# A change to a kernel

A Trainium2 kernel in Tile. Each change is traced through the code before it is run; then its result is given, and at the end why.

## The inputs

From the reference program:

~~~python
D_MODEL = 2048
BATCH = 1
SEQ = 512
DEPTH = 1
CHUNK = 64
Q_BLOCK = 128
EPS = 1e-6
A_HEADS = 8
A_HEAD_DIM = 64
A_V_DIM = 2 * A_HEAD_DIM
A_WIDTH = A_HEADS * A_V_DIM
QK_COLS = A_HEADS * 2 * A_HEAD_DIM
G_GROUPS = 8
G_CHUNK = 128
G_GROUP_DIM = 128
G_WIDTH = G_GROUPS * G_GROUP_DIM
N_BRANCHES = 2
IN_COLS = 2 * QK_COLS + A_WIDTH + 2 * G_WIDTH + N_BRANCHES * D_MODEL
SPLITS = [QK_COLS, 2 * QK_COLS, 2 * QK_COLS + A_WIDTH, 2 * QK_COLS + A_WIDTH + 2 * G_WIDTH]
P_HEADS = 8
P_NKEYS = 128
P_NEXPERTS = P_NKEYS * P_NKEYS
P_KEY_DIM = 256
P_HALF = P_KEY_DIM // 2
P_TOPK = 16
P_TOKEN_BLOCK = 128
kernel_name = "hybrid_diffattn_gmlp_peer_block"
_first_inputs = setup_inputs
_narrow_inputs = setup_inputs
~~~

The reference program's inputs, by name, type and shape:

~~~text
x: float32 [1, 512, 2048]
attn_norm: float32 [1, 2048]
w_in: float32 [1, 2048, 9216]
diff_lambda: float32 [1, 4, 64]
diff_subln: float32 [1, 128]
gmlp_norm: float32 [1, 1024]
gmlp_ws: float32 [1, 8, 128, 128]
gmlp_bs: float32 [1, 8, 128]
w_branch_a: float32 [1, 1024, 2048]
w_branch_b: float32 [1, 1024, 2048]
w_out: float32 [1, 2048, 2048]
ffn_norm: float32 [1, 2048]
peer_wq: float32 [1, 2048, 2048]
peer_subkeys: float32 [1, 2, 128, 128]
peer_u: float32 [1, 16384, 2048]
peer_v: float32 [1, 16384, 2048]
final_norm: float32 [2048]
~~~

## The kernel

This version passes the check below. Parts that the changes do not touch are left out, as marked.

~~~python
import math
from contextlib import ExitStack
import concourse.bass as bass
import concourse.tile as tile
from concourse import mybir
from concourse.masks import make_identity
F32 = mybir.dt.float32
BF16 = mybir.dt.bfloat16
F32R = mybir.dt.float32r
I32 = mybir.dt.int32
U32 = mybir.dt.uint32
AF = mybir.ActivationFunctionType
OP = mybir.AluOpType
AX = mybir.AxisListType
PSUM = bass.MemoryType.PSUM
DRAM = bass.MemoryType.DRAM
P = 128
D = 2048
T = 512
NT = T // P
KT = D // P
EPS = 1e-6
HEADS = 8
GROUPS = 8
TOPK = 16
NEXP = 16384
NE = NEXP // P
LAM_INIT = 0.8 - 0.6 * math.exp(0.0)
NEG = -3.0e38
NS = 1
TD = T - NS * P
SLOTS = HEADS * TOPK
VG = 8
GSTEP = 2
GCH = 16
NCH = TD // GCH
EARLY = 3
Q0, K0, Z0, G0 = 0, 8, 16, 24
V_NAT, Z_NAT, O_NAT = 0, 2, 4
def hybrid_block(ctx, tc, x, attn_norm, w_in, diff_lambda, diff_subln, gmlp_norm, wsT, gmlp_bs,
                 w_ab, w_nat, ffn_norm, w_q, skT, uT, u_emb, v_emb, v_tiles, final_norm, out):
    nc = tc.nc
    mm = nc.tensor.matmul
    const = ctx.enter_context(tc.tile_pool(name="const", bufs=1))
    dram = ctx.enter_context(tc.tile_pool(name="dram", bufs=1, space=DRAM))
    small = ctx.enter_context(tc.tile_pool(name="small", bufs=2))
    ident = const.tile([P, P], F32, name="ident")
    make_identity(nc, ident)
    mhalf = const.tile([P, 1], F32, name="mhalf")
    nc.gpsimd.memset(mhalf, -0.5)
    subln = const.tile([P, 1], F32, name="subln")
    nc.gpsimd.dma_start(subln, diff_subln)
    gmn = const.tile([P, GROUPS], F32, name="gmn")
    nc.gpsimd.dma_start(gmn, gmlp_norm)
    iota_i = const.tile([P, P], I32, name="iota_i")
    nc.gpsimd.iota(iota_i, pattern=[[1, P]], base=0, channel_multiplier=0)
    iota_f = const.tile([P, P], F32, name="iota_f")
    nc.vector.tensor_copy(iota_f, iota_i)
    x1_d = dram.tile([T, D], F32, name="x1_d")
    ga_d = dram.tile([NE // 2, P, 2, TD], F32, name="ga_d")
    g_d = dram.tile([NCH, P, NE, GCH], F32, name="g_d")
    def rsqrt(ss, n, scale, name, meanwhile=None):
        v = small.tile([P, n], F32, name=name + "v")
        y = small.tile([P, n], F32, name=name + "y")
        t = small.tile([P, n], F32, name=name + "t")
        nc.vector.tensor_scalar(v, ss, scale, EPS, op0=OP.mult, op1=OP.add)
        nc.gpsimd.tensor_tensor(y, v, mhalf.to_broadcast([P, n]), op=OP.pow)
        if meanwhile is not None:
            meanwhile()
        nc.vector.tensor_mul(t, y, y)
        nc.vector.tensor_mul(t, t, v)
        nc.vector.tensor_scalar(t, t, -0.5, 1.5, op0=OP.mult, op1=OP.add)
        nc.vector.tensor_mul(y, y, t)
        return y
    queued = mybir.DependencyInfo(mybir.DependencyClass.NoSync, mybir.DependencyReason.DATA)
    def split_low(low, full, high):
        return nc.vector.tensor_tensor(low, full, high.bitcast(F32), op=OP.subtract)
    def bcast_rows(ap, n):
        return bass.AP(tensor=ap.tensor, offset=ap.offset, ap=[[0, P], [1, n]])
    wp = ctx.enter_context(tc.tile_pool(name="wp", bufs=3))
    main = ExitStack()
    hp = main.enter_context(tc.tile_pool(name="hp", bufs=1, side="right"))
    pt_pool = main.enter_context(tc.tile_pool(name="pt", bufs=2, space=PSUM))
    pp_pool = main.enter_context(tc.tile_pool(name="pp", bufs=3, space=PSUM))
    def pp_tile(name="pp"):
        return pp_pool.tile([P, T], F32, tag="pp", name=name)
    def pt_tile(name="pt"):
        return pt_pool.tile([P, NT, P], F32, tag="pt", name=name)
    def load_split_ap(src, shape):
        raw = wp.tile(shape, F32, tag="raw", name="raw", bufs=4)
        nc.sync.dma_start(raw, src)
        hi = wp.tile(shape, F32R, tag="wh", name="wh")
        nc.scalar.copy(hi, raw)
        lo = wp.tile(shape, F32R, tag="wl", name="wl")
        split_low(lo, raw, hi)
        return hi, lo
    def load_split(src, half):
        return load_split_ap(src[half], [P, 8, P])
    def mm3(ps, hi, lo, xh, xl, k0, first, last, c0=0, c1=T):
        for k in range(8):
            mm(ps, hi[:, k, :], xh[:, k0 + k, c0:c1], start=first and k == 0, stop=False)
            mm(ps, hi[:, k, :], xl[:, k0 + k, c0:c1], start=False, stop=False)
            got = mm(ps, lo[:, k, :], xh[:, k0 + k, c0:c1], start=False, stop=last and k == 7)
        return got
    last_mm = [None]
    def project(src, xh, xl, name="pp", cuts=1):
        ps = pp_tile(name)
        ws = [load_split(src, half) for half in range(2)]
        n = T // cuts
        for c in range(0, T, n):
            for half in range(2):
                last_mm[0] = mm3(ps[:, c:c + n], *ws[half], xh, xl, 8 * half, half == 0, half == 1,
                                 c, c + n)
        return ps
    def project_rows(chunk, xh, xl, banks):
        for kk in range(KT // 2):
            hi, lo = load_split_ap(w_nat[chunk][kk], [P, 2, 512])
            for tb in range(NT):
                ts = slice(tb * P, (tb + 1) * P)
                for j in range(2):
                    k = 2 * kk + j
                    mm(banks[tb], xh[:, k, ts], hi[:, j, :], start=k == 0, stop=False)
                    mm(banks[tb], xh[:, k, ts], lo[:, j, :], start=False, stop=False)
                    mm(banks[tb], xl[:, k, ts], hi[:, j, :], start=False, stop=k == KT - 1)
    def transpose4(src, after=None):
        pt = pt_tile()
        for j in range(NT):
            got = nc.tensor.transpose(pt[:, j, :], src[:, j * P:(j + 1) * P], ident)
            if after is not None:
                tc.add_manual_dep(got.ins, after.ins.name, queued, reason="behind the next projection")
        return pt
    def row_scale(scr, src):
        ss = small.tile([P, 1], F32, name="ss")
        nc.scalar.activation(scr, src, AF.Square, accum_out=ss)
        return rsqrt(ss, 1, 1.0 / D, "nr")
    def square_sum(pool, ss, src):
        scr = pool.tile([P, 512], BF16, name="sqs")
        nc.scalar.activation(scr, src, AF.Square, accum_out=ss)
    def norm_columns(hn, src, r, gain, tb, xh, xl):
        for q in range(KT // 4):
            qs = slice(q * 512, (q + 1) * 512)
            nc.vector.scalar_tensor_tensor(hn[:, qs], src[:, qs], r, gain[:, qs],
                                           op0=OP.mult, op1=OP.mult)
            pt = transpose4(hn[:, qs])
            sl = (slice(None), slice(4 * q, 4 * q + 4), slice(tb * P, (tb + 1) * P))
            nc.scalar.copy(xh[sl], pt)
            split_low(xl[sl], pt, xh[sl])
    hH = hp.tile([P, KT, T], F32R, tag="hH", name="hH")
    hL = hp.tile([P, KT, T], F32R, tag="hL", name="hL")
    with tc.tile_pool(name="pre", bufs=2) as pre:
        gain = pre.tile([P, D], F32, name="gain", bufs=1)
        xs = [pre.tile([P, D], F32, name="xt", bufs=NT) for tb in range(NT)]
        nc.sync.dma_start(xs[0], x[0:P, :])
        nc.scalar.dma_start(gain, bcast_rows(attn_norm, D))
        for tb in range(1, NT):
            nc.sync.dma_start(xs[tb], x[tb * P:(tb + 1) * P, :])
        for tb in range(NT):
            hn = pre.tile([P, D], F32, name="hn")
# ... lines 159 to 161 left out
    def branch_tiles(i):
        abp = ab.enter_context(tc.tile_pool(name=f"abp{i}", bufs=1, side="right"))
        abH.append(abp.tile([P, 8, T], F32R, name=f"abH{i}"))
        abL.append(abp.tile([P, 8, T], F32R, name=f"abL{i}"))
    branch_tiles(0)
    with tc.tile_pool(name="att", bufs=2) as att, tc.tile_pool(name="att1", bufs=1) as att1, \
            tc.tile_pool(name="pS", bufs=1, space=PSUM) as pS_pool:
        dist_i = att1.tile([P, T], I32, name="dist_i")
        nc.gpsimd.iota(dist_i, pattern=[[-1, T]], base=T - P, channel_multiplier=1)
        dist = att1.tile([P, T], F32, name="dist")
# ... lines 172 to 174 left out
        dl = att1.tile([P, 4, 64], F32, name="dl")
        nc.gpsimd.dma_start(dl.rearrange("p a b -> p (a b)"), bcast_rows(diff_lambda, 256))
        lp = att1.tile([P, 2, 64], F32, name="lp")
        nc.vector.tensor_mul(lp, dl[:, 0::2, :], dl[:, 1::2, :])
        ls = att1.tile([P, 2], F32, name="ls")
        nc.vector.tensor_reduce(ls, lp, axis=AX.X, op=OP.add)
        le = att1.tile([P, 2], F32, name="le")
        nc.scalar.activation(le, ls, AF.Exp)
        nlam = att1.tile([P, 1], F32, name="nlam")
        nc.vector.tensor_sub(nlam, le[:, 1:2], le[:, 0:1])
        nc.vector.tensor_scalar(nlam, nlam, LAM_INIT, None, op0=OP.subtract)
        def attention_block(h, qb, qT, kT, vN, po):
# ... lines 187 to 190 left out
            pS = pS_pool.tile([P, 2, T], F32, tag="pS", name="pS")
# ... lines 192 to 195 left out
            s = att.tile([P, 2, T], F32, name="s")
# ... lines 197 to 199 left out
            nb = small.tile([P, 2], F32, name="nb")
            nc.vector.tensor_reduce(nb, s[:, :, :kv], axis=AX.X, op=OP.max)
            nc.vector.tensor_scalar(nb, nb, -0.125, None, op0=OP.mult)
            zs = small.tile([P, 2], F32, name="zs")
# ... lines 204 to 206 left out
            rz = small.tile([P, 2], F32, name="rz")
# ... lines 208 to 215 left out
            aT = att.tile([P, NT, P], F32, name="aT")
# ... lines 217 to 219 left out
        def attention_tail(h, po, after=None):
            o = att.tile([P, NT, P], F32, name="o")
            nc.scalar.copy(o, po)
            sq = att.tile([P, NT, P], F32, name="sq", bufs=1)
            nc.vector.tensor_mul(sq, o, o)
            ms = small.tile([P, NT], F32, name="ms")
# ... lines 226 to 229 left out
            oT = att.tile([P, T], F32, name="oT")
# ... lines 231 to 235 left out
        for h in range(HEADS):
            heads = []
            for base in (Q0, K0):
# ... lines 239 to 241 left out
                hi = att.tile([P, T], F32R, tag=f"h{base}", name=f"h{base}")
                nc.scalar.copy(hi, ps)
                lo = att.tile([P, T], F32R, tag=f"l{base}", name=f"l{base}")
# ... lines 245 to 247 left out
            if h % 4 == 0:
                vN = att1.tile([P, NT, 4 * P], F32, name="vN")
                pS = pS_pool.tile([P, 2, T], F32, tag="pS", name="pv")
                banks = [pp_tile("pv"), pp_tile("pv"), pS[:, 0, :], pS[:, 1, :]]
# ... lines 252 to 254 left out
            po = pS_pool.tile([P, NT, P], F32, tag="po", name="po")
# ... lines 256 to 260 left out
    with tc.tile_pool(name="gm", bufs=2, reuse_waits="tile") as gm, \
            tc.tile_pool(name="gm1", bufs=1, reuse_waits="tile") as gm1, \
            tc.tile_pool(name="pn", bufs=3, reuse_waits="tile", space=PSUM) as pn_pool:
        ws = gm1.tile([P, GROUPS, P], F32, name="ws")
# ... lines 265 to 267 left out
        bs = gm1.tile([P, GROUPS, P], F32, name="bs")
        nc.gpsimd.dma_start(bs.rearrange("p a b -> p (a b)"), bcast_rows(gmlp_bs, GROUPS * P))
        vv = gm1.tile([P, NT, GROUPS * P], F32, name="vv")
        ssq = gm1.tile([P, NT, 2], F32, name="vsq")
        for c in range(2):
            cs = slice(512 * c, 512 * c + 512)
            banks = [pp_tile("vv") if tb % 2 else pn_pool.tile([P, T], F32, name="pn") for tb in range(NT)]
# ... lines 275 to 278 left out
        ss = small.tile([P, NT], F32, name="vss")
        nc.vector.tensor_reduce(ss, ssq, axis=AX.X, op=OP.add)
# ... lines 281 to 283 left out
        for g in range(GROUPS):
            ps = project(w_in[Z0 + g], hH, hL, "uu")
            ut = gm.tile([P, T], F32, tag="zt", name="ut")
# ... lines 287 to 290 left out
            ob = gm.tile([P, NT, P], F32, name="ob")
# ... lines 292 to 299 left out
    mgp = mid.enter_context(tc.tile_pool(name="mgp", bufs=1, reuse_waits="tile"))
    mT = mgp.tile([P, KT, T], F32, name="mT")
    with tc.tile_pool(name="gt", bufs=2, reuse_waits="tile") as gt:
        for n in range(KT):
            for br in range(2):
                pg = project(w_in[G0 + KT * br + n], hH, hL, "gate")
                sg = gt.tile([P, T], F32, name="sg")
# ... lines 307 to 316 left out
    mH = hp.tile([P, KT, T], F32R, tag="hH", name="mH")
    mL = hp.tile([P, KT, T], F32R, tag="hL", name="mL")
# ... lines 319 to 322 left out
    sparse = ExitStack()
    spp = sparse.enter_context(tc.tile_pool(name="spp", bufs=1, reuse_waits="tile", side="right"))
    with tc.tile_pool(name="res", bufs=1, reuse_waits="tile") as res, \
            tc.tile_pool(name="res2", bufs=2, reuse_waits="tile") as res2, \
            tc.tile_pool(name="pn", bufs=3, reuse_waits="tile", space=PSUM) as pn_pool:
        x1 = res.tile([P, NT, D], F32, name="x1")
        ssq = res.tile([P, NT, 4], F32, name="ssq")
        nc.sync.dma_start(x1, x.rearrange("(b p) d -> p b d", p=P))
        gain = res.tile([P, D], F32, name="gain2")
        nc.gpsimd.dma_start(gain, bcast_rows(ffn_norm, D))
        for c in range(4):
            cs = slice(512 * c, 512 * c + 512)
            banks = [pp_tile("wo") if tb % 2 else pn_pool.tile([P, T], F32, name="pn") for tb in range(NT)]
# ... lines 336 to 339 left out
        ss = small.tile([P, NT], F32, name="x1s")
        nc.vector.tensor_reduce(ss, ssq, axis=AX.X, op=OP.add)
        rows = rsqrt(ss, NT, 1.0 / D, "xr")
        h2H = hp.tile([P, KT, T], F32R, tag="hH", name="h2H")
        h2L = hp.tile([P, KT, T], F32R, tag="hL", name="h2L")
        for tb in range(NT):
            nc.gpsimd.dma_start(x1_d[tb * P:(tb + 1) * P, :], x1[:, tb, :])
            hn = (spp if tb < NS else res2).tile([P, D], F32, name=f"hn2{tb < NS}")
# ... lines 348 to 350 left out
    keep = ctx.enter_context(tc.tile_pool(name="keep", bufs=1, reuse_waits="tile"))
    gat = ctx.enter_context(tc.tile_pool(name="gat", bufs=3, reuse_waits="tile"))
    slot_e = keep.tile([P, SLOTS], I32, name="slot_e")
    slot_g = keep.tile([P, SLOTS], F32, name="slot_g")
    slot_a = keep.tile([P, SLOTS], F32, name="slot_a")
    gap = ctx.enter_context(tc.tile_pool(name="gap", bufs=2, reuse_waits="tile"))
    gb_stack, rt = ExitStack(), ExitStack()
    gbp = gb_stack.enter_context(tc.tile_pool(name="gbp", bufs=2, reuse_waits="tile"))
    rtp = rt.enter_context(tc.tile_pool(name="rtp", bufs=1, reuse_waits="tile"))
    pg_pool = main.enter_context(tc.tile_pool(name="pg", bufs=3, reuse_waits="tile", space=PSUM))
    sk = rtp.tile([P, 2, P], F32, name="sk")
    nc.gpsimd.dma_start(sk, skT)
    score = [rtp.tile([P, 2 * HEADS, P], F32, name=f"score{tb}") for tb in range(EARLY, NT)]
    def lists(tb):
        k = tb % EARLY
        return (rtp.tile([P, 2 * HEADS, TOPK], F32, tag=f"tv{k}", name=f"tv{tb}"),
                rtp.tile([P, 2 * HEADS, TOPK], U32, tag=f"ti{k}", name=f"ti{tb}"),
                rtp.tile([P, HEADS, TOPK], F32, tag=f"cv{k}", name=f"cv{tb}"),
                rtp.tile([P, HEADS, TOPK], U32, tag=f"ci{k}", name=f"ci{tb}"))
    def top16(val, idx, src, scr):
        nc.vector.max(val[:, 0:8], src)
        nc.vector.max_index(idx[:, 0:8], val[:, 0:8], src)
        nc.vector.match_replace(scr, val[:, 0:8], src, NEG)
        nc.vector.max(val[:, 8:16], scr)
        nc.vector.max_index(idx[:, 8:16], val[:, 8:16], scr)
    def top_keys(tb, n, src):
        tv, ti = top[tb][:2]
        scr = rtp.tile([P, P], F32, name="tscr", bufs=2)
        top16(tv[:, n, :], ti[:, n, :], src, scr)
    def top_pairs(tb, h):
        tv, _, cv, ci = top[tb]
        cand = rtp.tile([P, TOPK, TOPK], F32, name="cand")
        nc.vector.tensor_tensor(
            cand, tv[:, 2 * h, :].unsqueeze(2).to_broadcast([P, TOPK, TOPK]),
            tv[:, 2 * h + 1, :].unsqueeze(1).to_broadcast([P, TOPK, TOPK]), op=OP.add)
        scr = rtp.tile([P, TOPK * TOPK], F32, name="cscr")
        top16(cv[:, h, :], ci[:, h, :], cand.rearrange("p a b -> p (a b)"), scr)
    feed = [(uT[i][half], [P, 8, P]) for i in range(NE) for half in range(2)]
    feed += [(v_tiles[g0 + e][q], [P, 2, 512])
             for g0 in range(0, NE // 2, VG // 2) for q in range(4) for e in range(VG // 2)]
    raws, halves = [], []
    def weights(k):
        while len(raws) < min(k + 7, len(feed)):
            src, shape = feed[len(raws)]
            raws.append(wp.tile(shape, F32, tag="raw", name="raw", bufs=4))
            nc.sync.dma_start(raws[-1], src)
            if len(halves) < min(k + 3, len(raws)):
                split_next()
        while len(halves) < min(k + 3, len(raws)):
            split_next()
        return halves[k][:2]
    def split_next():
        src, shape = raws[len(halves)], feed[len(halves)][1]
        hi = wp.tile(shape, F32R, tag="wh", name="wh")
        nc.scalar.copy(hi, src)
        lo = wp.tile(shape, F32R, tag="wl", name="wl")
        halves.append((hi, lo, split_low(lo, src, hi)))
    top = {tb: lists(tb) for tb in range(EARLY)}
    for n in range(2 * HEADS):
        ps = project(w_q[n], h2H, h2L, "wq", 2 if n == 0 else 1)
        qt = rtp.tile([P, T], F32, name="qt", bufs=2)
        nc.scalar.copy(qt, ps)
        pt = pt_tile("psc")
        for tb in range(NT):
            mm(pt[:, tb, :], qt[:, tb * P:(tb + 1) * P], sk[:, n % 2, :], start=True, stop=True)
        for tb in range(EARLY, NT):
# ... lines 417 to 419 left out
        for tb in range(EARLY):
# ... lines 421 to 423 left out
    state = {}
    def route(tb):
# ... lines 426 to 434 left out
        gate = slot_g.rearrange("p (h k) -> p h k", h=HEADS) if tb < NS else \
            rtp.tile([P, HEADS, TOPK], F32, name="gate")
# ... lines 437 to 439 left out
        gs = small.tile([P, HEADS], F32, name="gs")
        nc.vector.tensor_reduce(gs, gate, axis=AX.X, op=OP.add)
        nc.vector.reciprocal(gs, gs)
        nc.vector.tensor_mul(gate, gate, gs.unsqueeze(2).to_broadcast([P, HEADS, TOPK]))
        tif = rtp.tile([P, 2 * HEADS, TOPK], F32, name="tif")
# ... lines 445 to 448 left out
        for p in range(2):
            ru = rtp.tile([P, P], U32, name="ru")
# ... lines 451 to 454 left out
            rf = rtp.tile([P, HEADS, TOPK], F32, name="rf")
            nc.vector.tensor_copy(rf.rearrange("p a b -> p (a b)"), ru)
            sel = rtp.tile([P, HEADS, TOPK], F32, name=f"sel{p}")
            for hh in range(0, HEADS, 2):
                hs = slice(hh, hh + 2)
                oh = rtp.tile([P, 2, TOPK, TOPK], F32, name="oh")
# ... lines 461 to 470 left out
        if tb < NS:
            ef = rtp.tile([P, SLOTS], F32, name="ef")
            nc.vector.scalar_tensor_tensor(ef, cols[0], float(P), cols[1], op0=OP.mult, op1=OP.add)
            nc.vector.tensor_copy(slot_e, ef)
            state[tb] = True
            return
        pt = pt_tile("prt")
        for j, t in enumerate(cols + [gate.rearrange("p a b -> p (a b)")]):
            nc.tensor.transpose(pt[:, j, :], t, ident)
        idx = gbp.tile([P, 2, P], F32, name="idx")
        nc.vector.tensor_copy(idx, pt[:, 0:2, :])
        high = gbp.tile([P, P], F32R, name="high")
        nc.scalar.copy(high, pt[:, 2, :])
        low = gbp.tile([P, P], F32R, name="low")
        split_low(low, pt[:, 2, :], high)
        yield 1.0
        state[tb] = (idx, high.bitcast(F32), low.bitcast(F32))
    built = []
    def gate_ones(td):
        idx, high, low = state[NS + td // P]
        ts = slice(td % P, td % P + GSTEP)
        hot = []
        for p in range(2):
            o = gbp.tile([P, GSTEP, P], BF16 if p else F32R, name=f"o{p}", bufs=3 - p)
            nc.vector.tensor_tensor(
                o, iota_f.unsqueeze(1).to_broadcast([P, GSTEP, P]),
                idx[:, p, ts].unsqueeze(2).to_broadcast([P, GSTEP, P]), op=OP.is_equal)
            hot.append(o)
        return {"td": td, "parts": (high[:, ts], low[:, ts]), "hot": hot}
    def gate_scale(g):
        g["og"] = gbp.tile([P, GSTEP, 2, P], F32R, name="og")
        for j in range(GSTEP):
            for i in range(2):
                nc.scalar.mul(g["og"][:, j, i, :], g["hot"][1][:, j, :], g["parts"][i][:, j:j + 1])
    def gate_matmul(g):
        g["pg"] = pg_pool.tile([P, GSTEP, 2 * P], F32, name="pgt")
        for j in range(GSTEP):
            mm(g["pg"][:, j, :], g["hot"][0][:, j, :], g["og"][:, j, :, :].rearrange("p a b -> p (a b)"),
               start=True, stop=True)
    def gate_high(g):
        at = g["td"] % GCH
        if at == 0:
            built.append(gbp.tile([P, NE, GCH], F32, tag="gs", name="gs", bufs=2))
        g["to"] = built[-1][:, :, at:at + GSTEP].rearrange("p a t -> p t a")
        nc.scalar.copy(g["to"], g["pg"][:, :, :P])
    def gate_low(g):
        nc.vector.tensor_tensor(g["to"], g["to"], g["pg"][:, :, P:], op=OP.add)
    def gates():
        line = [None] * 4
        td, full = 0, None
        while td < TD or any(line) or full is not None:
            if full is not None:
                nc.scalar.dma_start(g_d[full], built[full])
                full = None
            if line[3]:
                gate_low(line[3])
                if line[3]["td"] % GCH == GCH - GSTEP:
                    full = line[3]["td"] // GCH
            if line[2]:
                gate_high(line[2])
            if line[1]:
                gate_matmul(line[1])
            if line[0]:
                gate_scale(line[0])
            now = None
            if td < TD and NS + td // P in state:
                now = gate_ones(td)
                td += GSTEP
            line = [now] + line[:3]
            yield
    def routes():
        for tb in range(NT):
            yield from route(tb)
    paced = mybir.DependencyInfo(mybir.DependencyClass.Sync, mybir.DependencyReason.DATA)
    def spread(i, first, last, total):
        return max(0, min(total, (i + 1 - first) * total // (last - first)))
    def gather(table, s):
        g = gat.tile([P, D], F32, tag="gat", name="gat")
        got = nc.gpsimd.indirect_dma_start(
            out=g, out_offset=None, in_=table,
            in_offset=bass.IndirectOffsetOnAxis(ap=slot_e[:, s:s + 1], axis=0))
        tc.add_manual_dep(got.ins, halves[-1][2].ins.name, paced,
                          reason="row sets spread over the dense products")
        return g
    rgen, ggen = routes(), gates()
    credit, fetched, dotted, rows = 0.0, 0, 0, {}
    ordered = ExitStack()
    ordered.enter_context(tc.manual_schedule())
    def finish(i, ps):
        ga = gap.tile([P, TD], F32, name="ga")
        nc.scalar.activation(ga, ps, AF.Gelu)
        nc.scalar.dma_start(ga_d[i // 2][:, i % 2, :], ga)
    nb, NG = NT - NS, NE // VG
    gas, gms, As, pools = {}, {}, {}, {}
    def load_ga(u):
        if u < 4 * NG:
            gas[u] = pools["vp"].tile([P, 2, TD], F32, name="vga", bufs=4)
            nc.sync.dma_start(gas[u], ga_d[u])
    def load_g(grp):
        if grp < NG:
            gms[grp] = pools["vp"].tile([P, NCH, VG, GCH], F32, name="vg", bufs=2)
            nc.sync.dma_start(
                gms[grp], g_d[:, :, grp * VG:(grp + 1) * VG, :].rearrange("c p e t -> p c e t"))
    def gated(u):
        if u < 4 * NG:
            for j in range(2):
                av = gas[u][:, j, :].rearrange("p (c t) -> p c t", c=NCH)
                nc.gpsimd.tensor_tensor(av, av, gms[u // 4][:, :, 2 * (u % 4) + j, :], op=OP.mult)
    def split_gated(u):
        if u < 4 * NG:
            grp, e0 = u // 4, 2 * (u % 4)
            pool = pools["accp" if grp % 2 else "vp"]
            for j in range(2):
                aH = pool.tile([P, TD], F32R, tag=f"aH{e0 + j}", name="aH", bufs=1)
                nc.scalar.copy(aH, gas[u][:, j, :])
                aL = pool.tile([P, TD], F32R, tag=f"aL{e0 + j}", name="aL", bufs=1)
                split_low(aL, gas[u][:, j, :], aH)
                As[grp, e0 + j] = aH, aL
    def open_pool(name, side, bufs=1):
        pools[name] = ctx.enter_context(
            tc.tile_pool(name=name, bufs=bufs, side=side, reuse_waits="tile"))
    before = None
    for i in range(NE):
        ps = pp_tile("pa")[:, :TD]
        for half in range(2):
            hi, lo = weights(2 * i + half)
            mm3(ps, hi, lo, h2H, h2L, 8 * half, half == 0, half == 1, NS * P)
# ... lines 598 to 600 left out
            if dotted < spread(step - 5, 16, 2 * NE - 5, SLOTS):
                g = rows.pop(dotted)
                nc.vector.scalar_tensor_tensor(g, g, 1.0, h2n, op0=OP.mult, op1=OP.mult,
                                               accum_out=slot_a[:, dotted:dotted + 1])
                dotted += 1
            if fetched < spread(step, 16, 2 * NE - 5, SLOTS):
# ... lines 607 to 610 left out
            if half == 1 and rgen is not None:
                credit += 0.0 if i < 2 else 3.4 if i < 11 else 1.1
                while credit > 0 and rgen is not None:
# ... lines 614 to 617 left out
                    else:
# ... lines 619 to 635 left out
        before = i, ps
    finish(*before)
    assert (0, VG - 1) in As and dotted == fetched == SLOTS
# ... lines 639 to 641 left out
    accp = pools["accp"]
    with tc.tile_pool(name="pv", bufs=6, space=PSUM, reuse_waits="tile") as pv_pool:
        sums = accp.tile([P, nb, 4], F32, name="sums")
        def settle(u, pv):
            q = u % 4
            cs = slice(512 * q, 512 * q + 512)
            for tb in range(nb):
                nc.vector.tensor_add(acc[:, tb, cs], acc[:, tb, cs], pv[tb])
                if u >= 4 * NG - 4:
                    square_sum(accp, sums[:, tb, q:q + 1], acc[:, tb, cs])
            if 4 * NG - 4 <= u < 4 * NG - 1:
                final_gain(cs)
        def final_gain(cs):
            for tb in range(nb):
                nc.vector.tensor_mul(acc[:, tb, cs], acc[:, tb, cs], fgain[:, cs])
        acc = accp.tile([P, nb, D], F32, name="acc")
        acc0 = accp.tile([P, D], F32, name="acc0")
        fgain = accp.tile([P, D], F32, name="fgain")
        nc.scalar.activation(slot_a, slot_a, AF.Gelu)
        nc.vector.tensor_mul(slot_a, slot_a, slot_g)
        fetched, added, k, before = 0, 0, 2 * NE, None
        def add_row():
            g = rows.pop(added)
            nc.vector.scalar_tensor_tensor(acc0, g, slot_a[:, added:added + 1], acc0,
                                           op0=OP.mult, op1=OP.add)
        units = 4 * NG
        for u in range(units):
            grp, q = divmod(u, 4)
            pv = [pv_pool.tile([P, 512], F32, name="pvt") for _ in range(nb)]
            for w in range(VG // 2):
                hi, lo = weights(k)
                k += 1
                for tb in range(nb):
                    ts = slice(tb * P, (tb + 1) * P)
                    for j in range(2):
                        aH, aL = As[grp, 2 * w + j]
                        opens, ends = w == 0 and j == 0, w == VG // 2 - 1 and j == 1
                        mm(pv[tb], aH[:, ts], hi[:, j, :], start=opens, stop=False)
                        mm(pv[tb], aH[:, ts], lo[:, j, :], start=False, stop=False)
                        mm(pv[tb], aL[:, ts], hi[:, j, :], start=False, stop=ends)
                if w == 0:
                    if q == 0:
                        load_g(grp + 2)
                    gated(u + 4)
                elif w == 1:
                    split_gated(u + 4)
                    load_ga(u + 8)
                if w == (2 if u > 1 else 3) and before is not None:
                    settle(*before)
                if u == 0:
                    cs = slice(512 * w, 512 * w + 512)
                    nc.scalar.dma_start(acc[:, :, cs],
                                        x1_d[NS * P:, cs].rearrange("(b p) d -> p b d", p=P))
                if u == 1 and w == 0:
                    nc.scalar.dma_start(acc0, x1_d[:P, :])
                if u == 4 and w == 0:
                    nc.scalar.dma_start(fgain, bcast_rows(final_norm, D))
                if u > 1 and added < fetched and (w % 2 == 1 or w == 0 and u % 4 == 0):
                    add_row()
                    added += 1
                    if added == SLOTS:
                        scr = gat.tile([P, D], F32, tag="gat", name="gat")
                        r0 = row_scale(scr, acc0)
                elif added == SLOTS and r0 is not None:
                    nc.vector.scalar_tensor_tensor(scr, acc0, r0, fgain, op0=OP.mult, op1=OP.mult)
                    nc.scalar.dma_start(out[:P, :], scr)
                    r0 = None
                if (u, w) > (1, 0) and fetched < SLOTS and fetched - added < 3:
                    rows[fetched] = gather(v_emb, fetched)
                    fetched += 1
            before = u, pv
        assert added == fetched == SLOTS, (added, fetched)
        settle(*before)
        ss = small.tile([P, nb], F32, name="fs")
        nc.vector.tensor_reduce(ss, sums, axis=AX.X, op=OP.add)
        r = rsqrt(ss, nb, 1.0 / D, "fr", lambda: final_gain(slice(1536, D)))
        for tb in range(nb):
            y = gat.tile([P, D], F32, tag="gat", name="gat")
            for half in range(2):
                cs = slice(1024 * half, 1024 * half + 1024)
                if half:
                    nc.scalar.mul(y[:, cs], acc[:, tb, cs], r[:, tb:tb + 1])
                else:
                    nc.vector.tensor_scalar(y[:, cs], acc[:, tb, cs], r[:, tb:tb + 1], None, op0=OP.mult)
                (nc.scalar if half else nc.sync).dma_start(
                    out[(NS + tb) * P:(NS + tb + 1) * P, cs], y[:, cs])
        ordered.close()
_ARGS = ["x", "attn_norm", "w_in", "diff_lambda", "diff_subln", "gmlp_norm", "wsT", "gmlp_bs", "w_ab",
         "w_nat", "ffn_norm", "w_q", "skT", "uT", "u_emb", "v_emb", "v_tiles",
         "final_norm"]
def _layout(inputs):
    import numpy as np
    a = {k: np.asarray(v) for k, v in inputs.items()}
    def tiles(w):
        k, n = w.shape
        return w.reshape(k // 1024, 8, P, n // P, P).transpose(3, 0, 2, 1, 4)
    def rows(w):
        k, n = w.shape
        return w.reshape(k // 256, 2, P, n // 512, 512).transpose(3, 0, 2, 1, 4)
    w = a["w_in"][0]
    got = {
# ... lines 743 to 758 left out
        "v_tiles": a["peer_v"][0].reshape(P, NE // 2, 2, 4, 512).transpose(1, 3, 0, 2, 4),
# ... lines 760 to 762 left out
def kernel(**inputs):
# ... lines 764 to 767 left out
    for name, a in _layout(inputs).items():
        arrays[f"in_{name}"] = a
        aps.append(nc.dram_tensor(f"in_{name}", a.shape, mybir.dt.from_np(a.dtype),
                                  kind="ExternalInput").ap())
    out = nc.dram_tensor("out_y", (T, D), F32, kind="ExternalOutput").ap()
# ... lines 773 to 777 left out
~~~

## The check

Each version is built for the chip and then run in the instruction-level simulator with its race detector on. The run must end, and the outputs must be finite and agree with the reference within bounds. A version can fail by a data race, a semaphore race, a deadlock, NaN or inf, wrong values, a read of memory that it has not written, or a refusal by the build. The simulator fills memory that was never written with NaN and refuses most reads of bytes that still belong to an earlier tile. Tile gives a tile its slot at its first write; tiles of one tag take their slots in the order in which the code first writes them, while other ready work may be reordered; a deadlock over slots is found when the kernel is built.

## Change 1, to the kernel above

~~~diff
--- before.py
+++ after.py
@@ -28,8 +28,13 @@
 LAM_INIT = 0.8 - 0.6 * math.exp(0.0)
 NEG = -3.0e38
 NS = 1
-TD = T - NS * P
+XT = 32
+XJ = P // XT
+T0 = NS * P + XT
+TD = T - T0
 SLOTS = HEADS * TOPK
+XS = SLOTS // XJ
+SETS = SLOTS + XS
 VG = 8
 GSTEP = 2
 GCH = 16
@@ -56,7 +61,14 @@
     nc.gpsimd.iota(iota_i, pattern=[[1, P]], base=0, channel_multiplier=0)
     iota_f = const.tile([P, P], F32, name="iota_f")
     nc.vector.tensor_copy(iota_f, iota_i)
+    fold = const.tile([P, P], F32, name="fold")
+    nc.vector.tensor_add(fold[:, :XT], ident[:, :XT], ident[:, XT:2 * XT])
+    for j in range(2, XJ):
+        nc.vector.tensor_add(fold[:, :XT], fold[:, :XT], ident[:, j * XT:(j + 1) * XT])
+    for j in range(1, XJ):
+        nc.vector.tensor_copy(fold[:, j * XT:(j + 1) * XT], fold[:, :XT])
     x1_d = dram.tile([T, D], F32, name="x1_d")
+    h2x_d = dram.tile([XT, D], F32, name="h2x_d")
     ga_d = dram.tile([NE // 2, P, 2, TD], F32, name="ga_d")
     g_d = dram.tile([NCH, P, NE, GCH], F32, name="g_d")
     def rsqrt(ss, n, scale, name, meanwhile=None):
@@ -348,11 +360,19 @@
             if tb < NS:
                 h2n = hn
             norm_columns(hn, x1[:, tb, :], rows[:, tb:tb + 1], gain, tb, h2H, h2L)
+            if tb == NS:
+                nc.gpsimd.dma_start(h2x_d, hn[:XT, :])
     keep = ctx.enter_context(tc.tile_pool(name="keep", bufs=1, reuse_waits="tile"))
     gat = ctx.enter_context(tc.tile_pool(name="gat", bufs=3, reuse_waits="tile"))
     slot_e = keep.tile([P, SLOTS], I32, name="slot_e")
     slot_g = keep.tile([P, SLOTS], F32, name="slot_g")
     slot_a = keep.tile([P, SLOTS], F32, name="slot_a")
+    xslot_e = keep.tile([P, XS], I32, name="xslot_e")
+    xslot_g = keep.tile([P, XS], F32, name="xslot_g")
+    xslot_a = keep.tile([P, XS], F32, name="xslot_a")
+    def slot(what, s):
+        t, x = {"e": (slot_e, xslot_e), "a": (slot_a, xslot_a)}[what]
+        return t[:, s:s + 1] if s < SLOTS else x[:, s - SLOTS:s - SLOTS + 1]
     gap = ctx.enter_context(tc.tile_pool(name="gap", bufs=2, reuse_waits="tile"))
     gb_stack, rt = ExitStack(), ExitStack()
     gbp = gb_stack.enter_context(tc.tile_pool(name="gbp", bufs=2, reuse_waits="tile"))
@@ -386,8 +406,7 @@
         scr = rtp.tile([P, TOPK * TOPK], F32, name="cscr")
         top16(cv[:, h, :], ci[:, h, :], cand.rearrange("p a b -> p (a b)"), scr)
     feed = [(uT[i][half], [P, 8, P]) for i in range(NE) for half in range(2)]
-    feed += [(v_tiles[g0 + e][q], [P, 2, 512])
-             for g0 in range(0, NE // 2, VG // 2) for q in range(4) for e in range(VG // 2)]
+    feed += [(v_tiles[grp][n], [P, 8, P]) for grp in range(NE // VG) for n in range(KT)]
     raws, halves = [], []
     def weights(k):
         while len(raws) < min(k + 7, len(feed)):
@@ -468,12 +487,21 @@
                 nc.vector.tensor_reduce(sel[:, hs].rearrange("p h k -> p (h k)"), ohf, axis=AX.X, op=OP.add)
                 yield 1.8
             cols.append(sel.rearrange("p h k -> p (h k)"))
-        if tb < NS:
+        if tb <= NS:
             ef = rtp.tile([P, SLOTS], F32, name="ef")
             nc.vector.scalar_tensor_tensor(ef, cols[0], float(P), cols[1], op0=OP.mult, op1=OP.add)
+        if tb < NS:
             nc.vector.tensor_copy(slot_e, ef)
             state[tb] = True
             return
+        if tb == NS:
+            ei = rtp.tile([XT, SLOTS], I32, name="ei")
+            nc.vector.tensor_copy(ei, ef[:XT, :])
+            gf = gate.rearrange("p a b -> p (a b)")
+            for j in range(XJ):
+                js, ps = slice(j * XS, (j + 1) * XS), slice(j * XT, (j + 1) * XT)
+                nc.scalar.dma_start(xslot_e[ps, :], ei[:, js])
+                nc.scalar.dma_start(xslot_g[ps, :], gf[:XT, js])
         pt = pt_tile("prt")
         for j, t in enumerate(cols + [gate.rearrange("p a b -> p (a b)")]):
             nc.tensor.transpose(pt[:, j, :], t, ident)
@@ -487,8 +515,8 @@
         state[tb] = (idx, high.bitcast(F32), low.bitcast(F32))
     built = []
     def gate_ones(td):
-        idx, high, low = state[NS + td // P]
-        ts = slice(td % P, td % P + GSTEP)
+        idx, high, low = state[(T0 + td) // P]
+        ts = slice((T0 + td) % P, (T0 + td) % P + GSTEP)
         hot = []
         for p in range(2):
             o = gbp.tile([P, GSTEP, P], BF16 if p else F32R, name=f"o{p}", bufs=3 - p)
@@ -503,40 +531,35 @@
             for i in range(2):
                 nc.scalar.mul(g["og"][:, j, i, :], g["hot"][1][:, j, :], g["parts"][i][:, j:j + 1])
     def gate_matmul(g):
-        g["pg"] = pg_pool.tile([P, GSTEP, 2 * P], F32, name="pgt")
+        g["pg"] = pg_pool.tile([P, GSTEP, P], F32, name="pgt")
         for j in range(GSTEP):
-            mm(g["pg"][:, j, :], g["hot"][0][:, j, :], g["og"][:, j, :, :].rearrange("p a b -> p (a b)"),
-               start=True, stop=True)
-    def gate_high(g):
+            for i in range(2):
+                mm(g["pg"][:, j, :], g["hot"][0][:, j, :], g["og"][:, j, i, :], start=i == 0, stop=i == 1)
+    def gate_out(g):
         at = g["td"] % GCH
         if at == 0:
             built.append(gbp.tile([P, NE, GCH], F32, tag="gs", name="gs", bufs=2))
-        g["to"] = built[-1][:, :, at:at + GSTEP].rearrange("p a t -> p t a")
-        nc.scalar.copy(g["to"], g["pg"][:, :, :P])
-    def gate_low(g):
-        nc.vector.tensor_tensor(g["to"], g["to"], g["pg"][:, :, P:], op=OP.add)
+        nc.scalar.copy(built[-1][:, :, at:at + GSTEP].rearrange("p a t -> p t a"), g["pg"])
     def gates():
-        line = [None] * 4
+        line = [None] * 3
         td, full = 0, None
         while td < TD or any(line) or full is not None:
             if full is not None:
                 nc.scalar.dma_start(g_d[full], built[full])
                 full = None
-            if line[3]:
-                gate_low(line[3])
-                if line[3]["td"] % GCH == GCH - GSTEP:
-                    full = line[3]["td"] // GCH
             if line[2]:
-                gate_high(line[2])
+                gate_out(line[2])
+                if line[2]["td"] % GCH == GCH - GSTEP:
+                    full = line[2]["td"] // GCH
             if line[1]:
                 gate_matmul(line[1])
             if line[0]:
                 gate_scale(line[0])
             now = None
-            if td < TD and NS + td // P in state:
+            if td < TD and (T0 + td) // P in state:
                 now = gate_ones(td)
                 td += GSTEP
-            line = [now] + line[:3]
+            line = [now] + line[:2]
             yield
     def routes():
         for tb in range(NT):
@@ -548,7 +571,7 @@
         g = gat.tile([P, D], F32, tag="gat", name="gat")
         got = nc.gpsimd.indirect_dma_start(
             out=g, out_offset=None, in_=table,
-            in_offset=bass.IndirectOffsetOnAxis(ap=slot_e[:, s:s + 1], axis=0))
+            in_offset=bass.IndirectOffsetOnAxis(ap=slot("e", s), axis=0))
         tc.add_manual_dep(got.ins, halves[-1][2].ins.name, paced,
                           reason="row sets spread over the dense products")
         return g
@@ -560,7 +583,9 @@
         ga = gap.tile([P, TD], F32, name="ga")
         nc.scalar.activation(ga, ps, AF.Gelu)
         nc.scalar.dma_start(ga_d[i // 2][:, i % 2, :], ga)
-    nb, NG = NT - NS, NE // VG
+    NG = NE // VG
+    blocks = [(a, min(TD, a + P - (T0 + a) % P)) for a in [0] + [c for c in range(1, TD) if (T0 + c) % P == 0]]
+    nb = len(blocks)
     gas, gms, As, pools = {}, {}, {}, {}
     def load_ga(u):
         if u < 4 * NG:
@@ -594,16 +619,16 @@
         ps = pp_tile("pa")[:, :TD]
         for half in range(2):
             hi, lo = weights(2 * i + half)
-            mm3(ps, hi, lo, h2H, h2L, 8 * half, half == 0, half == 1, NS * P)
+            mm3(ps, hi, lo, h2H, h2L, 8 * half, half == 0, half == 1, T0)
             step = 2 * i + half
             if ggen is not None and next(ggen, "end") == "end":
                 ggen = None
-            if dotted < spread(step - 5, 16, 2 * NE - 5, SLOTS):
+            if dotted < spread(step - 5, 16, 2 * NE - 5, SETS):
                 g = rows.pop(dotted)
-                nc.vector.scalar_tensor_tensor(g, g, 1.0, h2n, op0=OP.mult, op1=OP.mult,
-                                               accum_out=slot_a[:, dotted:dotted + 1])
+                nc.vector.scalar_tensor_tensor(g, g, 1.0, h2n if dotted < SLOTS else h2x,
+                                               op0=OP.mult, op1=OP.mult, accum_out=slot("a", dotted))
                 dotted += 1
-            if fetched < spread(step, 16, 2 * NE - 5, SLOTS):
+            if fetched < spread(step, 16, 2 * NE - 5, SETS):
                 rows[fetched] = gather(u_emb, fetched)
                 fetched += 1
             if half == 0 and before is not None:
@@ -615,6 +640,10 @@
                     if cost is None:
                         rgen = None
                         rt.close()
+                        h2x = sparse.enter_context(tc.tile_pool(
+                            name="xp", bufs=1, side="right", reuse_waits="tile")).tile([P, D], F32, name="h2x")
+                        for j in range(XJ):
+                            nc.scalar.dma_start(h2x[j * XT:(j + 1) * XT, :], h2x_d)
                     else:
                         credit -= cost
             if "vp" not in pools and rgen is None and ggen is None:
@@ -635,96 +664,129 @@
                     load_g(1)
         before = i, ps
     finish(*before)
-    assert (0, VG - 1) in As and dotted == fetched == SLOTS
+    assert (0, VG - 1) in As and dotted == fetched == SETS
     sparse.close()
     main.close()
     open_pool("accp", "right")
     accp = pools["accp"]
-    with tc.tile_pool(name="pv", bufs=6, space=PSUM, reuse_waits="tile") as pv_pool:
+    with tc.tile_pool(name="pv", bufs=4, space=PSUM, reuse_waits="tile") as pv_pool, \
+            tc.tile_pool(name="py", bufs=4, space=PSUM, reuse_waits="tile") as py_pool:
+        accT = accp.tile([P, KT, TD], F32, name="accT")
+        acc0 = accp.tile([P, D], F32, name="acc0")
+        accx = accp.tile([P, D], F32, name="accx")
+        fgain = accp.tile([P, D], F32, name="fgain")
         sums = accp.tile([P, nb, 4], F32, name="sums")
-        def settle(u, pv):
-            q = u % 4
+        nc.gpsimd.memset(sums, 0.0)
+        for a, g in ((slot_a, slot_g), (xslot_a, xslot_g)):
+            nc.scalar.activation(a, a, AF.Gelu)
+            nc.vector.tensor_mul(a, a, g)
+        fetched, added, k, before = 0, 0, 2 * NE, None
+        last = KT * (NG - 1)
+        ys, yps = [], {}
+        def settle(step, pv):
+            grp, n = divmod(step, KT)
+            if grp == 0:
+                nc.scalar.copy(accT[:, n, :], pv)
+            else:
+                nc.vector.tensor_add(accT[:, n, :], accT[:, n, :], pv)
+        def turn(n):
+            q = n // 4
+            if n % 4 == 0:
+                for b in range(nb):
+                    yps[b] = py_pool.tile([P, 4, P], F32, name="yps")
+            for b, (c0, c1) in enumerate(blocks):
+                nc.tensor.transpose(yps[b][:c1 - c0, n % 4, :], accT[:, n, c0:c1], ident)
+        def gather_out(q):
             cs = slice(512 * q, 512 * q + 512)
-            for tb in range(nb):
-                nc.vector.tensor_add(acc[:, tb, cs], acc[:, tb, cs], pv[tb])
-                if u >= 4 * NG - 4:
-                    square_sum(accp, sums[:, tb, q:q + 1], acc[:, tb, cs])
-            if 4 * NG - 4 <= u < 4 * NG - 1:
+            for b, (c0, c1) in enumerate(blocks):
+                y = ys[b][:c1 - c0, cs]
+                nc.vector.tensor_add(y, y, yps[b][:c1 - c0].rearrange("p a b -> p (a b)"))
+                scr = accp.tile([P, 512], BF16, name="sqs", bufs=2)
+                nc.scalar.activation(scr[:c1 - c0], y, AF.Square, accum_out=sums[:c1 - c0, b, q:q + 1])
+            if q < 3:
                 final_gain(cs)
         def final_gain(cs):
-            for tb in range(nb):
-                nc.vector.tensor_mul(acc[:, tb, cs], acc[:, tb, cs], fgain[:, cs])
-        acc = accp.tile([P, nb, D], F32, name="acc")
-        acc0 = accp.tile([P, D], F32, name="acc0")
-        fgain = accp.tile([P, D], F32, name="fgain")
-        nc.scalar.activation(slot_a, slot_a, AF.Gelu)
-        nc.vector.tensor_mul(slot_a, slot_a, slot_g)
-        fetched, added, k, before = 0, 0, 2 * NE, None
-        def add_row():
-            g = rows.pop(added)
-            nc.vector.scalar_tensor_tensor(acc0, g, slot_a[:, added:added + 1], acc0,
-                                           op0=OP.mult, op1=OP.add)
-        units = 4 * NG
-        for u in range(units):
-            grp, q = divmod(u, 4)
-            pv = [pv_pool.tile([P, 512], F32, name="pvt") for _ in range(nb)]
-            for w in range(VG // 2):
-                hi, lo = weights(k)
-                k += 1
-                for tb in range(nb):
-                    ts = slice(tb * P, (tb + 1) * P)
-                    for j in range(2):
-                        aH, aL = As[grp, 2 * w + j]
-                        opens, ends = w == 0 and j == 0, w == VG // 2 - 1 and j == 1
-                        mm(pv[tb], aH[:, ts], hi[:, j, :], start=opens, stop=False)
-                        mm(pv[tb], aH[:, ts], lo[:, j, :], start=False, stop=False)
-                        mm(pv[tb], aL[:, ts], hi[:, j, :], start=False, stop=ends)
-                if w == 0:
-                    if q == 0:
-                        load_g(grp + 2)
-                    gated(u + 4)
-                elif w == 1:
-                    split_gated(u + 4)
-                    load_ga(u + 8)
-                if w == (2 if u > 1 else 3) and before is not None:
-                    settle(*before)
-                if u == 0:
-                    cs = slice(512 * w, 512 * w + 512)
-                    nc.scalar.dma_start(acc[:, :, cs],
-                                        x1_d[NS * P:, cs].rearrange("(b p) d -> p b d", p=P))
-                if u == 1 and w == 0:
-                    nc.scalar.dma_start(acc0, x1_d[:P, :])
-                if u == 4 and w == 0:
-                    nc.scalar.dma_start(fgain, bcast_rows(final_norm, D))
-                if u > 1 and added < fetched and (w % 2 == 1 or w == 0 and u % 4 == 0):
-                    add_row()
-                    added += 1
-                    if added == SLOTS:
-                        scr = gat.tile([P, D], F32, tag="gat", name="gat")
-                        r0 = row_scale(scr, acc0)
-                elif added == SLOTS and r0 is not None:
-                    nc.vector.scalar_tensor_tensor(scr, acc0, r0, fgain, op0=OP.mult, op1=OP.mult)
-                    nc.scalar.dma_start(out[:P, :], scr)
-                    r0 = None
-                if (u, w) > (1, 0) and fetched < SLOTS and fetched - added < 3:
-                    rows[fetched] = gather(v_emb, fetched)
-                    fetched += 1
-            before = u, pv
-        assert added == fetched == SLOTS, (added, fetched)
+            for b, (c0, c1) in enumerate(blocks):
+                nc.vector.tensor_mul(ys[b][:c1 - c0, cs], ys[b][:c1 - c0, cs], fgain[:c1 - c0, cs])
+        def add_row(s):
+            g = rows.pop(s)
+            acc = acc0 if s < SLOTS else accx
+            nc.vector.scalar_tensor_tensor(acc, g, slot("a", s), acc, op0=OP.mult, op1=OP.add)
+        def finish_rows(acc, t0, n):
+            scr = gat.tile([P, D], F32, tag="gat", name="gat")
+            r = row_scale(scr, acc)
+            nc.vector.scalar_tensor_tensor(scr, acc, r, fgain, op0=OP.mult, op1=OP.mult)
+            nc.scalar.dma_start(out[t0:t0 + n, :], scr[:n, :])
+        def fold_rows():
+            for q in range(4):
+                cs = slice(512 * q, 512 * q + 512)
+                ps = py_pool.tile([P, 4, P], F32, name="yps").rearrange("p a b -> p (a b)")
+                mm(ps, fold, accx[:, cs], start=True, stop=True)
+                nc.scalar.copy(accx[:, cs], ps)
+        for step in range(KT * NG):
+            grp, n = divmod(step, KT)
+            u, w = divmod(step, 4)
+            hi, lo = weights(k)
+            k += 1
+            pv = pv_pool.tile([P, TD], F32, name="pvt")
+            for j in range(VG):
+                aH, aL = As[grp, j]
+                mm(pv, hi[:, j, :], aH, start=j == 0, stop=False)
+                mm(pv, hi[:, j, :], aL, start=False, stop=False)
+                mm(pv, lo[:, j, :], aH, start=False, stop=j == VG - 1)
+            if w == 0:
+                if n == 0:
+                    load_g(grp + 2)
+                gated(u + 4)
+            elif w == 1:
+                split_gated(u + 4)
+                load_ga(u + 8)
+            if before is not None:
+                settle(*before)
+                if before[0] >= last:
+                    turn(before[0] - last)
+                    if before[0] % 4 == 3:
+                        gather_out((before[0] - last) // 4)
+            before = step, pv
+            if step == 1:
+                nc.scalar.dma_start(acc0, x1_d[:P, :])
+                nc.gpsimd.memset(accx, 0.0)
+                nc.scalar.dma_start(accx[:XT, :], x1_d[P:T0, :])
+            if step == 8:
+                nc.scalar.dma_start(fgain, bcast_rows(final_norm, D))
+            if added < spread(step - 4, 4, last - 14, SETS):
+                add_row(added)
+                added += 1
+                if added == SLOTS:
+                    finish_rows(acc0, 0, P)
+                if added == SETS:
+                    fold_rows()
+                    finish_rows(accx, P, XT)
+            if fetched < spread(step, 4, last - 14, SETS):
+                rows[fetched] = gather(v_emb, fetched)
+                fetched += 1
+            if step == last:
+                for b, (c0, c1) in enumerate(blocks):
+                    ys.append(gat.tile([P, D], F32, tag="gat", name="gat"))
+                    nc.scalar.dma_start(ys[b][:c1 - c0, :], x1_d[T0 + c0:T0 + c1, :])
+        assert added == fetched == SETS, (added, fetched)
         settle(*before)
+        turn(KT - 1)
+        gather_out(3)
         ss = small.tile([P, nb], F32, name="fs")
         nc.vector.tensor_reduce(ss, sums, axis=AX.X, op=OP.add)
         r = rsqrt(ss, nb, 1.0 / D, "fr", lambda: final_gain(slice(1536, D)))
-        for tb in range(nb):
-            y = gat.tile([P, D], F32, tag="gat", name="gat")
+        for b, (c0, c1) in enumerate(blocks):
+            y = ys[b]
             for half in range(2):
                 cs = slice(1024 * half, 1024 * half + 1024)
                 if half:
-                    nc.scalar.mul(y[:, cs], acc[:, tb, cs], r[:, tb:tb + 1])
+                    nc.scalar.mul(y[:c1 - c0, cs], y[:c1 - c0, cs], r[:c1 - c0, b:b + 1])
                 else:
-                    nc.vector.tensor_scalar(y[:, cs], acc[:, tb, cs], r[:, tb:tb + 1], None, op0=OP.mult)
+                    nc.vector.tensor_scalar(y[:c1 - c0, cs], y[:c1 - c0, cs], r[:c1 - c0, b:b + 1], None,
+                                            op0=OP.mult)
                 (nc.scalar if half else nc.sync).dma_start(
-                    out[(NS + tb) * P:(NS + tb + 1) * P, cs], y[:, cs])
+                    out[T0 + c0:T0 + c1, cs], y[:c1 - c0, cs])
         ordered.close()
 _ARGS = ["x", "attn_norm", "w_in", "diff_lambda", "diff_subln", "gmlp_norm", "wsT", "gmlp_bs", "w_ab",
          "w_nat", "ffn_norm", "w_q", "skT", "uT", "u_emb", "v_emb", "v_tiles",
@@ -756,7 +818,7 @@
         "uT": a["peer_u"][0].reshape(P, NE, 2, 8, P).transpose(1, 2, 4, 3, 0),
         "u_emb": a["peer_u"][0],
         "v_emb": a["peer_v"][0],
-        "v_tiles": a["peer_v"][0].reshape(P, NE // 2, 2, 4, 512).transpose(1, 3, 0, 2, 4),
+        "v_tiles": a["peer_v"][0].reshape(P, NE // VG, VG, KT, P).transpose(1, 3, 0, 2, 4),
         "final_norm": a["final_norm"].reshape(1, D),
     }
     return {k: np.ascontiguousarray(got[k]) for k in _ARGS}
~~~

### Trace

1. The diff in order.
   - Constants: `XT=32`, `XJ=4`, `T0=160`, `TD=352`, `XS=32`, `SETS=160`, so `NCH=22`.
   - `fold` [128,128] in `const`; `h2x_d` in DRAM, written from `hn[:XT]` at `tb == NS`.
   - `xslot_e/g/a` [128,32] in `keep`, and the helper `slot`.
   - `feed` and `v_tiles` change to [P,8,P] tiles.
   - `route` adds `ei` and the DMAs into `xslot_*`.
   - The gate pipeline has three stages, with high and low summed in PSUM (`pgt`, 1 KiB).
   - `gather` and the dot products run over `SETS` with tag `gat`; `h2x` sits in a new pool `xp`.
   - The last phase has `accT`, `accx`, pools `pv` (4) and `py` (4), `turn`, `gather_out`, `fold_rows`, `finish_rows` and `ys`.

2. `fold`. The first add gives ident columns 0..31 plus 32..63, and j=2,3 add the rest, so fold[k,m]=1 for k mod 32 = m and m<32. The copies repeat those columns three times. All 128 columns are written before use.

3. `h2x_d`. For tb=1, `hn` comes from `res2` and `norm_columns` writes all four 512-column parts before the DMA. Rows 0..31 are tokens 128..159, matching `T0=160`.

4. `route(1)`. `ef` is computed for tb<=1. `ei[:, js]` goes to partitions 32j..32j+31, so partition 32j+t, column c holds slot 32j+c of token 128+t. `gate` is an rtp tile here, and `gf[:XT, js]` matches. The four pieces cover all 128 partitions. `xslot_e` is first read by set 128, far later than route 1.

5. Gates. At td=0 the state index is 160//128=1 and the columns 32..33; at td=96 it is 2, column 0; at td=350 it is 510//128=3, columns 126..127. In `gate_matmul`, j=0 runs start then stop, and then j=1 starts in the same bank. The Trainium skill (PSUM) says a `first_mm` clears bits over the whole bank and not data. Group 0 is already complete, so its sum survives. `gate_out` at td%16==14 sets `full`, and the DMA follows on the next trip. 352/16=22 leaves no remainder.

6. Dense products. `mm3(..., T0)` reads 160:512, width 352, into `ps[:, :352]`. The widths agree.

7. Layout of V. reshape(128,16,8,16,128) transposed (1,3,0,2,4) gives [grp,n,p,e,d], row p*128+grp*8+e. `uT` uses p*128+i with i=8*grp+e. They agree. `hi[:, j, :]` stationary [128,128] and `aH` moving [128,352] give [d, token] in 1408 bytes of one bank. The feed grows by 16*16=256 entries and the loop takes 256.

8. Last-phase PSUM: 4+4=8 banks, with `main` closed first. `turn` takes three `yps` tiles per four n; the next three come after `gather_out` of the previous set in code, because `gather_out(q)` runs in the trip with before[0]%4==3 and `turn` for n=4 in the next. Slots close.

9. Blocks: [0], 96, 224, giving (0,96),(96,224),(224,352). Block 0 uses 96 partitions of `yps`, `ys` and `sums`; `sums` is set to zero first, so rows 96..127 of column 0 are defined.

10. `fold_rows`: `accx` rows 0..31 start as x1, the others as zero. Summing the four row groups gives x1 plus all contributions. `finish_rows` writes out[128:160] from `scr[:32]`. Correct.

11. Slots of `gat` in the last phase; bufs=3. Gathers follow `spread(step,4,226,160)` = (step-3)*160//222 and adds the same with step-4. The lag of 4 is worth 4*0.7207=2.88 sets, so at most three rows are live after a gather. For `scr` at added==128: step 185 has adds 178*160//222=128 and earlier gathers 181*160//222=130. Two rows are live and `scr` is the third. The three `ys` at step 240 come after the last add at step 229. This fits.

12. Slots of `gat` in the first phase; bufs=3 is unchanged. Gathers follow (step-15)*160//235; dots use `step - 5`.
   - Step 16: 0. Step 17: 320//235=1, gather 0.
   - Step 18: 480//235=2, gather 1.
   - Step 19: 640//235=2, none.
   - Step 20: 800//235=3, gather 2.
   - Step 21: 960//235=4, gather 3. The dot count here is spread(16)=160//235=0, so no row has been popped.
   - Step 22: dot count spread(17)=1, the first dot.
   
   The fourth tile is thus first written at step 21 while rows 0, 1 and 2 all have their only readers later in the code.

13. Was that so before? With 128 sets the lag of 5 is worth 5*128/235=2.72, so never more than three. By hand: gathers at step 17 (256//235=1), 19 (512//235=2), 21 (768//235=3), 23 (1024//235=4). The dot at step 22 has 256//235=1 and precedes step 23's gather. Three slots were exactly enough; with 160 sets the lag is 3.40 and four are needed. It recurs in the middle: step 68 has gathers 53*160//235=36 and dots 48*160//235=32.

14. Can the scheduler slide dot 0 ahead of gather 3? This region lies within `tc.manual_schedule()`, entered before the loop and closed at the end. If it keeps code order, gather 3 is first in line and needs a slot; every slot is freed only by a dot after it in the order, at step 22 or later. None can be issued, and that is a slot cycle found by the build. If the mode held order only per engine, dot 0 on VectorE would not need gather 3 on GpSimd and the cycle would vanish.

15. `h2x`. `xp` opens on the right above `spp` once `rt` closes, and `sparse.close()` frees both. The first dot with set 128 needs (step-20)*160//235 > 128, at about step 210. `h2x` is filled by four 32-row DMAs covering 128 partitions. Whether `rgen` ends before that depends partly on hidden route lines, but `vp` also needs it early.

16. Space. In the last phase `accp` is about 5 KiB larger (71680 against 66560 bytes for the main tiles), while `vp` shrinks by 5 KiB (`vga`, `vg`, `aH/aL`). `keep` and `const` add under 1 KiB. The total cannot be formed.

17. Weighing. The arithmetic, layouts, banks and first writes close. The one fault found is the fourth live `gat` tile at step 21 with three slots under a fixed order, met on every schedule that keeps code order. The last phase has a lag of 4 and fits, while the first phase keeps 5. The forecast is a slot deadlock reported by the build; the remaining doubt is how strict the manual order is.

Verdict before the run: it deadlocks (chance of passing: 22 in 100).

### Result

The version passed the check. It also gave the right result on a Trainium2 chip.

## Why change 1 passed

A near version read memory that it had not written, or went out of bounds:

~~~text
RuntimeError: Attempt to read data for sbuf tensor sums_22318 (id: 3011) accessed memory that's potentially conflicting with
  - h2L_8304 (line 356, 
~~~

From that version to this one:

~~~diff
--- before.py
+++ after.py
@@ -677,4 +677,5 @@
         fgain = accp.tile([P, D], F32, name="fgain")
         sums = accp.tile([P, nb, 4], F32, name="sums")
+        nc.gpsimd.memset(sums, 0.0)
         for a, g in ((slot_a, slot_g), (xslot_a, xslot_g)):
             nc.scalar.activation(a, a, AF.Gelu)
~~~

The place most exposed is the ragged first block. With `T0` = 160, `blocks` is (0,96), (96,224), (224,352), so `gather_out` writes only `sums[:c1 - c0, b, q:q + 1]`, 96 partitions, for b=0. The later `nc.vector.tensor_reduce(ss, sums, axis=AX.X, op=OP.add)` reads all 128 partitions. Partitions 96..127 of column 0, four floats each, are written only by `nc.gpsimd.memset(sums, 0.0)`. That line precedes the partial writes, and Tile orders the overlapping accesses.

The near version differs by that line alone. Its message names `sums` and `h2L`: the pool `hp` ended at `main.close()`, and `accp` reuses its bytes, so the reduction met another tile's data. The rule, that such a read is refused, comes from the check's text and the message. The garbage would have reached only `r[96:128, 0]`, which no output uses, since every later use is cut to `[:c1 - c0]`.

The three `gat` slots also hold. Gather 3 at step 21 waits for dot 0 at step 22, but dot 0 needs only gather 0, `h2n` and earlier VectorE work, none of which, in the printed lines, needs gather 3. The wait is thus one-way between engines. That `manual_schedule` permits this is likely, inferred from the build succeeding.

The trace in hindsight. Step 17 went wrong: it forecast from the first of the two readings that step 14 had left open. The counts in step 12 are right: `dotted < spread(step - 5, 16, 2 * NE - 5, SETS)` gives 0 at step 21 while four sets are fetched. The false move was to treat four tiles in code order as a cycle, assuming one global order over GpSimd and VectorE without checking it. Step 14 even set out the per-engine reading that removes the cycle, yet step 17 still made the deadlock its forecast, with 22 in 100 left for a pass.

The stated Tile rule fixes the first writes within one tag and lets other ready work move. Dot 0 reads `rows.pop(0)`, already gathered, and is not a first write of a `gat` tile. The gather's manual dependency points back to `halves[-1][2]`, an earlier split. Tracing these edges at step 21 shows no path from gather 3 back to dot 0. Step 13's "four are needed" therefore holds for running without a stall, not for correctness. Step 9 did find the line that the near version lacks, though it did not name the full-height `tensor_reduce` as the reader.

To carry over. When a change makes more tiles of one tag live in code order than `bufs` allows, follow the dependency edges across engines for a real cycle before forecasting deadlock. When a change makes a block shorter than 128 partitions, find who writes the remaining rows before any full-height read.
